# A change to a kernel

A Trainium2 kernel in raw Bass for eight cores. Each change is traced through the code before it is run; then its result is given, and at the end why.

## The inputs

From the reference program:

~~~python
D_MODEL = 1024
BATCH = 4
SEQ = 8192
DEPTH = 1
MIX_WIDTH = D_MODEL
POOL_WIDTH = MIX_WIDTH // 2
POOL_WINDOWS = (2, 4, 8, 16)
N_POOL_GROUPS = len(POOL_WINDOWS)
POOL_GROUP_DIM = POOL_WIDTH // N_POOL_GROUPS
ATTN_WIDTH = MIX_WIDTH - POOL_WIDTH
HEAD_DIM = 64
N_HEADS = ATTN_WIDTH // HEAD_DIM
DILATED_PATTERNS = ((128, 1), (512, 4), (2048, 16))
BLOCK = 128
N_BUCKETS = 32
MAX_DISTANCE = 2048
D_FF = 4 * D_MODEL
NORM_EPS = 1e-6
NEG_INF = -1e30
def setup_inputs(seed: int = 0) -> dict:
    key = jax.random.key(seed)
    ks = jax.random.split(key, 12)
    f32 = jnp.float32
    nrm = lambda k, shape, scale: jax.random.normal(k, shape, f32) * scale
    return {
        "x": nrm(ks[0], (BATCH, SEQ, D_MODEL), 1.0),
        "mix_norm_g": 1.0 + nrm(ks[1], (D_MODEL,), 0.02),
        "w_in": nrm(ks[2], (D_MODEL, POOL_WIDTH + 3 * ATTN_WIDTH), D_MODEL ** -0.5),
        "pool_w": nrm(ks[3], (N_POOL_GROUPS, POOL_GROUP_DIM, POOL_GROUP_DIM), POOL_GROUP_DIM ** -0.5),
        "pool_scale": 1.0 + nrm(ks[4], (POOL_WIDTH,), 0.02),
        "q_norm_g": 1.0 + nrm(ks[5], (HEAD_DIM,), 0.02),
        "k_norm_g": 1.0 + nrm(ks[6], (HEAD_DIM,), 0.02),
        "rel_bias": nrm(ks[7], (N_BUCKETS, N_HEADS), 0.1),
        "w_out": nrm(ks[8], (MIX_WIDTH, D_MODEL), MIX_WIDTH ** -0.5),
        "mlp_norm_g": 1.0 + nrm(ks[9], (D_MODEL,), 0.02),
        "w_up": nrm(ks[10], (D_MODEL, D_FF), D_MODEL ** -0.5),
        "w_down": nrm(ks[11], (D_FF, D_MODEL), D_FF ** -0.5),
    }
~~~

## The kernel

This version passes the check below. Parts that the changes do not touch are left out, as marked.

~~~python
import math
import numpy as np
import concourse.bass as bass
import concourse.mybir as mybir
from concourse.bass_utils import run_bass_kernel_spmd
F32 = mybir.dt.float32
BF16 = mybir.dt.bfloat16
ALU = mybir.AluOpType
AF = mybir.ActivationFunctionType
NCORES = 8
D = 1024
SEQ = 8192
NOWN = 4096
CH = 2048
NCTX = 3 * CH
NBLK = NCTX // 512
DFF = 4096
EPS = 1e-6
NEG = -30000.0
DILS = (1, 4, 16)
POOLW = (2, 4, 8, 16)
NW = 14
def _bucket(n):
    if n < 16:
        return n
    d_f = np.float32(max(n, 1))
    val = np.log(d_f / np.float32(16)) / np.float32(math.log(2048 / 16)) * np.float32(16)
    return min(16 + int(np.int32(val)), 31)
# ... lines 29 to 44 left out
def _host_consts(half):
    oh, mk = _bias_consts()
    invc = np.zeros((128, 64), np.float32)
    for g, w in enumerate(POOLW):
        for r in range(4):
            for il in range(4):
                invc[:, g * 16 + r * 4 + il] = 1.0 / (min(4 * il + r + 1, w) if half == 0 else w)
    hv = np.full((128, 64), 1.0 if half == 1 else 0.0, np.float32)
    return dict(c_oh=oh, c_mk=mk, c_id=np.eye(128, dtype=np.float32), c_invc=invc, c_hv=hv)
class Plan:
    def __init__(self):
        self.steps = []
        self.total = {}
        self.n = {}
        self.banks = list(range(8))
        self.zs = []
        self.ev_end = {}
        self.open = set()
    def count(self, name):
        i = self.n.get(name, 0)
        self.n[name] = i + 1
        return i
    def bump(self, sem, by=1):
        v = self.total.get(sem, 0)
        self.total[sem] = v + by
        return v
    def bank(self, b=None):
        if b is None:
            b = next(x for x in self.banks if x not in self.open)
        self.banks.remove(b)
        self.banks.append(b)
        return b, self.bump("mb%d" % b)
    def add(self, kind, **k):
        k["kind"] = kind
        self.steps.append(k)
        return k
    def join(self, names):
        self.steps.append(dict(kind="JOIN", totals={n: self.total[n] for n in names if n in self.total}))
def x_load(P, b):
    if b:
        P.bump("x_ld%d" % (b % 3), 32)
    P.add("XL", b=b, free_mm=P.n.get("mm_end%d" % (b - 3), 0))
def x_square(P, b, s, eng):
    P.add("XQ", b=b, s=s, eng=eng, n=P.bump("x_sq_" + eng))
def x_sum(P, b, sq):
    bank, use = P.bank()
    P.bump("x_on")
    P.bump("x_rs")
    P.add("XO", b=b, bank=bank, use=use, sq=sq, free=P.ev_end.get(b - 2))
def x_column(P, b):
    P.bump("x_dg")
    P.bump("x_rt")
    P.add("XT", b=b)
def w_load(P, what):
    P.add("WL", what=what, mm=P.total.get("mm", 0))
def w_fold(P, what, kts):
    for kt in kts:
        P.add("WF", what=what, kt=kt, n=P.bump("ws_" + what))
def proj_group(P, pend, b, what, e):
    own = b >= 4
    bank, use = P.bank(e if b == 0 and what == "k" else None)
    mm = P.bump("mm")
    k = dict(b=b, what=what, e=e, bank=bank, use=use, mm=mm)
    P.ev_end[b] = (bank, use)
    if what in ("q", "k"):
        k.update(z=P.count("z"), zn=P.bump("z_mul_" + what), raw_free=P.zs[-4] if len(P.zs) >= 4 else None)
        P.zs.append((what, k["zn"]))
    elif what == "u":
        if own and e == 0:
            P.bump("u_carry")
    P.add("G", **k)
    if what in ("q", "k"):
        pend.append([1, lambda: square_qk(P, k)])
        pend.append([3, lambda: finish_qk(P, k)])
    elif what == "v" and e == 3:
        P.bump("vst", 16)
        uses = [(s["bank"], s["use"]) for s in P.steps if s["kind"] == "G" and s["b"] == b and s["what"] == "v"]
        P.add("VS", b=b, uses=uses)
    elif what == "u" and e == 3 and own:
        uses = [(s["bank"], s["use"]) for s in P.steps if s["kind"] == "G" and s["b"] == b and s["what"] == "u"]
        pend.append([1, lambda: window_a(P, b, 0, uses)])
        pend.append([2, lambda: window_b(P, b, 0, 0)])
        pend.append([2, lambda: window_b(P, b, 0, 1)])
        for g in range(2):
            pend.append([3 + g, lambda g=g: pool_out(P, b, g)])
            pend.append([4 + g, lambda g=g: pool_mix(P, b, g)])
        pend.append([4, lambda: window_a(P, b, 1, uses)])
        for o in range(4):
            pend.append([5 + o, lambda o=o: window_b(P, b, 1, o)])
        for g in range(2, 4):
            pend.append([7 + g, lambda g=g: pool_out(P, b, g)])
            pend.append([8 + g, lambda g=g: pool_mix(P, b, g)])
def square_qk(P, k):
    P.bump("z_sq")
    P.add("ZQ", z=k["z"], bank=k["bank"], use=k["use"])
def finish_qk(P, k):
    z = k["z"]
    bank, use = P.bank()
    P.bump("k_bones")
    P.bump("k_rs")
    P.bump("zst%d" % (z % 5), 16)
    P.add("ZB", z=z, zn=k["zn"], bank=bank, use=use, what=k["what"], e=k["e"], b=k["b"], rs_free=P.zs[z - 2] if z >= 2 else None)
def window_a(P, b, half, uses):
    P.add("WA", b=b, half=half, uses=uses, at=P.bump("w_a", 2), free_wb=P.total.get("w_b", 0), free_up=P.total.get("u_pool", 0))
def window_b(P, b, half, o):
    P.add("WB", b=b, half=half, o=o, at=P.bump("w_b"), w_a=P.total["w_a"], free_up=P.total.get("u_pool", 0))
def pool_out(P, b, g):
    edge = b == 4
    k = dict(b=b, g=g, edge=edge, i=P.bump("u_pool"), w_a=P.total["w_a"], w_b=P.total["w_b"])
    if edge:
        k["edge_n"] = P.bump("u_edge", 2)
    P.add("UP", **k)
def pool_mix(P, b, g):
    bank, use = P.bank()
    i = P.bump("u_mm")
    P.bump("ust%d" % (i % 2), 16)
    P.add("UM", b=b, g=g, i=i, bank=bank, use=use)
def tick(pend):
    for d in pend:
        d[0] -= 1
    while True:
        due = [d for d in pend if d[0] <= 0]
        if not due:
            return
        d = due[0]
        pend.remove(d)
        d[1]()
OWN_ORDER = "u0 q0 u1 u2 q1 u3 v0 q2 v1 q3 v2 k0 v3 k1 k2 k3".split()
HALO_ORDER = "k0 v0 k1 v1 k2 v2 k3 v3".split()
LAST_ORDER = "q0 k0 v0 q1 k1 v1 q2 k2 v2 q3 k3 v3 u0 u1 u2 u3".split()
FIRST_ORDER = "k0 k1 k2 k3 v0 v1 v2 v3".split()
def block_thunks(P, pend, b, sq_next):
    order = LAST_ORDER if b >= 10 else OWN_ORDER if b >= 4 else (["u0", "u1", "u2", "u3"] if b == 3 else []) + (HALO_ORDER if b else FIRST_ORDER)
    n = len(order)
    at = {}
    def put(frac, f):
        at.setdefault(min(n - 1, int(n * frac)), []).append(f)
    if b + 2 < NBLK and b:
        put(0, lambda: x_load(P, b + 2))
    if b == 0:
        put(0.4, lambda: w_fold(P, "v", range(8)))
    if b in (1, 2):
        what = "uq"[b - 1]
        put(0, lambda: w_load(P, what))
        for s in range(4):
            put(0.55 + 0.12 * s, lambda s=s: w_fold(P, what, (2 * s, 2 * s + 1)))
    if b + 1 < NBLK:
        for s in range(4):
            put(0.25 + 0.1 * s, lambda s=s: x_square(P, b + 1, s, sq_next))
        put(0.75, lambda: x_sum(P, b + 1, sq_next))
        put(0.9, lambda: x_column(P, b + 1))
    def thunk(i):
        proj_group(P, pend, b, order[i][0], int(order[i][1]))
        for f in at.get(i, ()):
            f()
        tick(pend)
        if i == n - 1:
            P.n["mm_end%d" % b] = P.total["mm"]
    return [lambda i=i: thunk(i) for i in range(n)]
def table_first(P):
    uses = [P.bank() for _ in range(3)]
    P.bump("f_mm", 3)
    P.bump("fd_st", 16)
    P.add("TF", uses=uses)
def table_load(P, pw):
    P.bump("hk_ld%d" % pw, 16)
    P.add("TH", pw=pw)
def table_exp(P, pw, hg):
    P.bump("t_exp")
    P.add("TM", pw=pw, hg=hg)
def convert(P):
    i = P.count("conv")
    P.bump("conv_o" if i < 2 else "conv_u" if i < 10 else "conv_d%d" % (i - 10), 16)
    P.add("CONV", i=i)
def unit_list():
    units = [(2, -1, [(2 * i, 0), (2 * i + 1, 0)]) for i in range(8)]
    for g in range(4):
        units += [(0, g, [(0, 4 * g), (0, 4 * g + 1)]), (0, g, [(0, 4 * g + 2), (0, 4 * g + 3)])]
        units += [(1, g, [(0, g), (1, g)]), (1, g, [(2, g), (3, g)])]
    return units
UNITS = unit_list()
def pair_loads(P, c, j):
    pi = (c - 1) * 4 + j
    kl_free = (pi - 1) * 48 if pi >= 2 else 0
    out = [(kl_free, "KL", dict(c=c, j=j, slot=pi % 2, use=pi // 2, free=kl_free))]
    for hh in range(2):
        H = 2 * pi + hh
        fr = 24 * (H - 1) if pi else 0
        out.append((fr, "QL", dict(c=c, j=j, hh=hh, free=fr)))
    first = (pi - 1) * 48 + 24
    out.append((first + 8 if pi else 0, "VL2", dict(c=c, j=j, use=pi, free=first + 8 if pi else 0)))
    for g in range(-1, 4):
        fr = first + 8 + 4 * (min(g + 1, 3) + 1)
        out.append((fr if pi else 0, "VL1", dict(c=c, j=j, g=g, use=pi, free=fr if pi else 0)))
    return out
def emit_load(P, kind, k):
    if kind == "KL":
        P.bump("kl%d" % k["slot"], 16)
        k["stores"] = {n: P.total[n] for n in ("zst0", "zst1", "zst2", "zst3", "zst4")}
    elif kind == "QL":
        P.bump("ql%d" % k["hh"], 16)
        k["stores"] = {n: P.total[n] for n in ("zst0", "zst1", "zst2", "zst3", "zst4")}
    elif kind == "VL2":
        P.bump("vl2", 32)
        k["stores"] = {"vst": P.total["vst"]}
    else:
        P.bump("vl1_%d" % (k["g"] + 1), 32)
        k["stores"] = {"vst": P.total["vst"]}
    P.add(kind, **k)
PROJ_SEMS = ("x_ld0 x_ld1 x_ld2 x_sq_act x_sq_pool x_on x_rs x_dg x_rt mm u_carry u_pool u_edge u_mm ust0 ust1 w_a w_b "
             "z_sq k_bones k_rs z_mul_q z_mul_k zst0 zst1 zst2 zst3 zst4 vst").split()
def attention(P, pend, loads, fill, conv_at):
    n = 2 * 8 * 24
    fill = list(fill)
    for idx in range(0, n + 2, 2):
        for i in ((idx, idx + 1) if idx < n else ()):
            H, s = i // 24, i % 24
            p, g, blocks = UNITS[s]
            c, j, hh = 1 + H // 8, (H % 8) // 2, H % 2
            bank = 2 + i % 2
            use = P.bump("mb%d" % bank)
            P.bump("sc")
            P.bump("p_mul")
            P.add("S", c=c, i=i, H=H, s=s, p=p, blocks=blocks, j=j, hh=hh, bank=bank, use=use)
        while fill and fill[0][0] <= idx + 1:
            fill.pop(0)[1]()
        if idx in conv_at:
            convert(P)
        tick(pend)
        tick(pend)
        for i in ((idx - 2, idx - 1) if idx >= 2 else ()):
            H, s = i // 24, i % 24
            p, g, blocks = UNITS[s]
            c, j, hh = 1 + H // 8, (H % 8) // 2, H % 2
            P.bump("pv")
            P.add("PV", c=c, i=i, H=H, s=s, p=p, blocks=blocks, j=j, hh=hh,
                  sums=None if i else [P.total["mb%d" % b] for b in range(4, 8)])
            if s >= 8 and s % 4 == 3:
                on = P.bump("o_ln")
                P.bump("o_cp")
                P.add("ON", H=H, hh=hh, g=g, i=i, on=on, pair=H // 2)
                if hh:
                    def ex(H=H, j=j, c=c, g=g, on=on):
                        y = P.bump("o_ex")
                        P.bump("y_mul")
                        P.bump("yst%d" % (y % 2), 16)
                        P.add("OY", pair=H // 2, j=j, c=c, g=g, y=y, on=on)
                    pend.append([2, ex])
            for ld in [x for x in loads if x[0] <= i + 1 and (x[2]["c"] == 1 or P.n.get("kv_end"))]:
                loads.remove(ld)
                emit_load(P, ld[1], ld[2])
    while pend:
        tick(pend)
    assert not fill
def spread(fill, start, end):
    return [(start + int((end - start) * i / len(fill)), f) for i, f in enumerate(fill)]
def mlp_items():
    items = [("o", 0, m, 0) for m in range(8)] + [("n", 0, 0, 0)] + [("-", 0, 0, 0)] * 8
    for B in range(8):
        items += [("u", B, f, 0) for f in range(32)]
        for gi in range(32):
            items.append(("d", B, gi // 4, gi % 4))
            if B < 7:
                if gi < 16 and gi % 2 == 0:
                    items.append(("o", B + 1, gi // 2, 0))
                if gi == 20:
                    items.append(("n", B + 1, 0, 0))
    return items
ITEMS = mlp_items()
TILES = [it for it in ITEMS if it[0] in "oud"]
TILE_AT = {it: w for w, it in enumerate(TILES)}
def load_weight(P):
    w = P.count("lw")
    if w < len(TILES):
        P.bump("wr%d" % (w % NW), 16)
        P.add("LW", wt=w, tile=TILES[w])
def first_weights(P):
    for _ in range(NW):
        load_weight(P)
def load_mix(P, B):
    P.bump("mix_ld", 16)
    P.add("LM", B=B, stores={n: P.total[n] for n in ("ust0", "ust1", "yst0", "yst1")},
          free=TILE_AT[("o", B - 1, 7, 0)] + 1 if B else 0)
def load_resid(P, B):
    P.bump("xr_ld%d" % (B % 2), 16)
    P.add("XR", B=B)
def mlp_item(P, it):
    what, B, m, q = it
    if what == "-":
        return
    if what == "n":
        bank, use = P.bank()
        P.bump("c_on")
        P.bump("c_rs")
        P.bump("c_nm", 8)
        P.add("CN", B=B, bank=bank, use=use)
        return
    w = TILE_AT[it]
    P.bump("wc")
    if what == "o":
        bank, use = P.bank()
        P.bump("c_sq")
        P.add("CO", B=B, m=m, wt=w, bank=bank, use=use, ct_free=TILE_AT[("u", B - 1, 31, 0)] + 1 if B else 0)
    elif what == "u":
        bank, use = P.bank()
        P.bump("ff")
        P.add("CU", B=B, f=m, wt=w, u=P.count("u"), bank=bank, use=use, ff_free=TILE_AT[("d", B - 1, 7, 3)] + 1 if B else 0)
        if B < 7 and m == 4:
            load_resid(P, B + 1)
        if B < 7 and m == 28:
            load_mix(P, B + 1)
    else:
        if q == 0:
            P.d_bank = P.bank()
            P.open.add(P.d_bank[0])
        bank, use = P.d_bank
        if q == 3:
            P.open.discard(bank)
            P.banks.remove(bank)
            P.banks.append(bank)
            P.bump("st%d" % ((B % 2) * 8 + m), 16)
        P.add("CD", B=B, m=m, q=q, wt=w, bank=bank, use=use)
    load_weight(P)
def make_plan():
    P = Plan()
    pend = []
# ... lines 371 to 376 left out
    P.add("GJ")
    P.banks = [4, 5, 6, 7, 0, 1, 2, 3]
    x_sum(P, 0, "act")
    x_column(P, 0)
    for b in range(4):
        for i, t in enumerate(block_thunks(P, pend, b, "act")):
            t()
            if b == 3 and i == 8:
                table_first(P)
    tab = [lambda pw=pw: table_load(P, pw) for pw in range(6)]
    tab += [lambda pw=pw, hg=hg: table_exp(P, pw, hg) for pw in range(6) for hg in range(2)]
    for b in range(4, 8):
        for i, t in enumerate(block_thunks(P, pend, b, "act" if b < 7 else "pool")):
            t()
            if tab and i % 3 == 1:
                tab.pop(0)()
            if i == 12 and b in (5, 7):
                convert(P)
    for t in tab:
        t()
    while pend:
        tick(pend)
    loads = [ld for c in (1, 2) for j in range(4) for ld in pair_loads(P, c, j)]
    for ld in [x for x in loads if x[0] == 0]:
        loads.remove(ld)
        emit_load(P, ld[1], ld[2])
    P.banks = [b for b in P.banks if b < 2]
    def kv_end():
        P.n["kv_end"] = 1
    def joined():
        P.join(PROJ_SEMS)
        first_weights(P)
        load_resid(P, 0)
    proj = [t for b in range(8, 12) for t in block_thunks(P, pend, b, "pool")]
    for t in proj[:16]:
        t()
    items = [lambda it=it: mlp_item(P, it) for it in ITEMS]
    cut = ITEMS.index(("u", 3, 20, 0))
    fill = spread(proj[16:], 0, 180)
    fill += [(172, kv_end), (192, joined), (194, lambda: load_mix(P, 0))] + spread(items[:cut], 198, 386)
    fill.sort(key=lambda x: x[0])
    attention(P, pend, loads, fill, tuple(range(6, 150, 18)) + tuple(range(152, 232, 10)))
    P.banks += [2, 3]
    for t in items[cut:]:
        t()
    return P
def build():
    nc = bass.Bass("TRN2", target_bir_lowering=False)
    def din(name, shape, dt=F32):
        return nc.dram_tensor(name, list(shape), dt, kind="ExternalInput").ap()
    xT = din("xT", [NBLK, 128, 8 * 512])
# ... lines 428 to 443 left out
    out = nc.dram_tensor("out", [8, 8, 128, 512], F32, kind="ExternalOutput").ap()
    wo_bf = nc.dram_tensor("wo_bf", [2, 128, 4096], BF16).ap()
    wup_bf = nc.dram_tensor("wup_bf", [8, 128, 4096], BF16).ap()
    wdn_bf = nc.dram_tensor("wdn_bf", [8, 128, 4096], BF16).ap()
    fd = nc.dram_tensor("fd", [8, 1536], F32).ap()
    ksc = nc.dram_tensor("ksc", [4, 128, NCTX], BF16).ap()
    qsc = nc.dram_tensor("qsc", [4, 128, NOWN], BF16).ap()
    vsc = nc.dram_tensor("vsc", [4, NCTX, 192], BF16).ap()
    mixs = nc.dram_tensor("mixs", [8, 128, NOWN], BF16).ap()
    def sb(name, shape, dt):
        return nc.alloc_sbuf_tensor(name, list(shape), dt)
    ARENA = 210432
# ... lines 456 to 461 left out
    ps = nc.alloc_psum_tensor("ps", [128, 8 * 512], F32)
    def bank(i):
        return ps[:, i * 512:(i + 1) * 512]
    class Carver:
        def __init__(self, at=0):
            self.at = at
        def take(self, nbytes, dt=BF16):
            a = arena[:, self.at // 2:(self.at + nbytes) // 2]
            self.at += nbytes
            assert self.at <= ARENA, self.at
            return a if dt == BF16 else a.bitcast(F32)
    invc = small[:, 0:64]
    pscale = small[:, 64:68]
# ... lines 475 to 483 left out
    A = Carver()
    winv = A.take(32768).rearrange("p (u k e) -> p u k e", u=4, k=8)
    aT = [A.take(8192).rearrange("p (k t) -> p k t", k=8) for _ in range(3)]
    xsq = A.take(8192).rearrange("p (k t) -> p k t", k=8)
    rstd = [A.take(2048, F32) for _ in range(2)]
    raw = [A.take(2048, F32) for _ in range(4)]
    sq = [A.take(1024) for _ in range(3)]
    rsqk = [A.take(2048, F32) for _ in range(2)]
    zs = [A.take(1024) for _ in range(5)]
    diag = A.take(2048, F32).rearrange("p (e t) -> p e t", e=4)
    identf = A.take(512, F32)
    vs = A.take(6144).rearrange("p (j r d) -> p j r d", j=4, r=4)
    ub = A.take(8448, F32).rearrange("p (g r c) -> p g r c", g=4, r=4)
    ubf = ub.rearrange("p g r c -> p g (r c)")
    l1 = A.take(4224, F32).rearrange("p (g r c) -> p g r c", g=2, r=4)
    l1f = l1.rearrange("p g r c -> p g (r c)")
    l2 = A.take(4224, F32).rearrange("p (g r c) -> p g r c", g=2, r=4)
    pooled = [A.take(1024) for _ in range(2)]
    us = [A.take(1024) for _ in range(2)]
    C_END = A.at
    tabs = A.take(12288)
    tabv = tabs.rearrange("p (n w q) -> p n w q", n=24, w=2)
    mark = A.at
    Kr = [A.take(8192).rearrange("p (w t) -> p w t", w=2) for _ in range(2)]
    qr = [A.take(4096) for _ in range(2)]
# ... lines 509 to 511 left out
    PT = [A.take(1024) for _ in range(4)]
    num = A.take(8192, F32)
    rden = A.take(8192, F32)
    ys = [A.take(1024) for _ in range(2)]
    T = Carver(mark)
    ohs = T.take(6144, F32)[0:32, :]
    mks = T.take(6144, F32)[0:8, :]
    fs = T.take(6144, F32)[0:8, :]
    rb = T.take(32, F32)[0:32, :]
    wst = [T.take(16384, F32).rearrange("p (k e) -> p k e", k=8) for _ in range(2)]
    hk = [T.take(4096, F32).rearrange("p (h q) -> p h q", h=8) for _ in range(6)]
    C = Carver()
    wring = [C.take(2048).rearrange("p (k c) -> p k c", k=8) for _ in range(NW)]
    cT = C.take(8192).rearrange("p (k t) -> p k t", k=8)
    ffT = C.take(32768).rearrange("p (f t) -> p f t", f=32)
    hT = [C.take(16384, F32).rearrange("p (m t) -> p m t", m=8) for _ in range(2)]
    mixb = C.take(8192).rearrange("p (k t) -> p k t", k=8)
    rl = [C.take(2048, F32) for _ in range(2)]
    rstc = C.take(2048, F32)
    assert C.at <= C_END, C.at
    class Once:
        def __init__(self, e):
            self.e = e
            self.passed = {}
        def wait_ge(self, sem, value):
            if self.passed.get(sem.name, 0) < value:
                self.passed[sem.name] = value
                self.e.wait_ge(sem, value)
    P = make_plan()
    names = sorted(set(P.total) | {"ld_act", "ld_pool", "g_mix", "idn", "eps", "gq", "hvc", "v_ones", "xp0", "xp1", "xp2", "xp3",
                                   "wl_k0", "wl_k1", "wl_k2", "wl_k3", "wl_v0", "wl_v1", "wl_v2", "wl_v3", "wl_u", "wl_q", "q_zero"})
    S = {n: nc.alloc_semaphore(name=n) for n in names}
    def r4(ap):
        return ap.rearrange("p (r a) -> p r a", r=4)
    def qcols(t, p, r, n):
        if p == 0:
            v = t.rearrange("p (b r a) -> p b r a", b=4, r=4)
            return v[:, n // 4, :, 32 * (n % 4):32 * (n % 4) + 32]
        if p == 1:
            return t[:, 512 * n + 128 * r:512 * n + 128 * r + 128]
        v = t.rearrange("p (b c) -> p b c", b=4)
        o = 128 * (r % 4) + r // 4
        return v[:, :, o:o + 125:4]
    def kcols(t, p, r, n):
        o = 128 * DILS[p] * n + r
        return t[:, o:o + 127 * DILS[p] + 1:DILS[p]]
    def vstat(p, r, n, wh, hh):
        n = n - 1 + wh
        if p == 2:
            t = X2[:, wh, r, :]
        else:
            t = X1[:, n + 1, :] if p == 0 else X1[:, 17 + 4 * (n + 1) + r, :]
        return t[:, 64 * hh:64 * hh + 128]
    def pe(e):
        ew = Once(e)
        ew.wait_ge(S["eps"], 5)
        for k in P.steps:
# ... lines 569 to 603 left out
            elif kind == "ZB":
                ew.wait_ge(S["z_sq"], k["z"] + 1)
                if k["use"]:
                    ew.wait_ge(S["mb%d" % k["bank"]], k["use"])
                e.matmul(bank(k["bank"]), lhsT=bones[:], rhs=sq[k["z"] % 3], start=True, stop=True).then_inc(S["k_bones"], 1)
            elif kind == "UM":
                ew.wait_ge(S["ld_pool"], 16)
# ... lines 611 to 706 left out
    def act(e):
        ew = Once(e)
# ... lines 709 to 720 left out
        for k in P.steps:
# ... lines 722 to 739 left out
            elif kind == "ZQ":
                z = k["z"]
                ew.wait_ge(S["mb%d" % k["bank"]], k["use"] + 1)
                if z >= 3:
                    ew.wait_ge(S["k_bones"], z - 2)
                e.activation(out=sq[z % 3], in_=raw[z % 4], func=AF.Square).then_inc(S["z_sq"], 1)
            elif kind == "ZB":
                z = k["z"]
                ew.wait_ge(S["k_bones"], z + 1)
                if k["rs_free"]:
                    ew.wait_ge(S["z_mul_" + k["rs_free"][0]], k["rs_free"][1] + 1)
                e.activation(out=rsqk[z % 2], in_=bank(k["bank"]), func=AF.Ln, scale=1.0 / 64, bias=eps_t).then_inc(S["mb%d" % k["bank"]], 1)
                ew.wait_ge(S["mb%d" % k["bank"]], k["use"] + 1)
                e.activation(out=rsqk[z % 2], in_=rsqk[z % 2], func=AF.Exp, scale=-0.5).then_inc(S["k_rs"], 1)
            elif kind == "UM":
                i = k["i"]
# ... lines 756 to 759 left out
            elif kind == "TM":
# ... lines 761 to 768 left out
                else:
                    src = bass.AP(src.tensor, src.offset + 127, [list(src.ap[0]), [128, 4], [-1, 128]])
                e.activation(out=dst, in_=src, func=AF.Exp).then_inc(S["t_exp"], 1)
            elif kind == "S":
                i, b = k["i"], k["bank"]
# ... lines 774 to 808 left out
    def dve(e):
        ew = Once(e)
# ... lines 811 to 818 left out
        for k in P.steps:
# ... lines 820 to 839 left out
            elif kind == "G":
                b, what, ei, bk = k["b"], k["what"], k["e"], k["bank"]
                if what != "v":
                    ew.wait_ge(S["x_rs"], b + 1)
                    ew.wait_ge(S["mm"], k["mm"] + 1)
                if what == "u":
                    if ei == 0 and b >= 4:
                        if b > 4:
                            ew.wait_ge(S["u_pool"], 4 * (b - 4))
                        e.tensor_copy(out=ub[:, :, :, 0:4], in_=ub[:, :, :, 128:132]).then_inc(S["u_carry"], 1)
                    if b >= 4:
                        ew.wait_ge(S["u_carry"], b - 3)
                        e.tensor_tensor(out=ub[:, ei, :, 4:132], in0=r4(bank(bk)), in1=r4(rstd[b % 2]), op=ALU.mult).then_inc(S["mb%d" % bk], 1)
                    else:
                        e.tensor_tensor(out=ub[:, ei, :, 128:132], in0=bank(bk)[:, 0:16].rearrange("p (r c) -> p r c", r=4),
                                        in1=r4(rstd[b % 2])[:, :, 124:128], op=ALU.mult).then_inc(S["mb%d" % bk], 1)
                elif what == "v":
                    ew.wait_ge(S["x_rt"], b + 1)
                    ew.wait_ge(S["mm"], k["mm"] + 1)
                    if b and ei == 0:
                        ew.wait_ge(S["vst"], 16 * b)
                    if ei == 0 and b == 0:
                        ew.wait_ge(S["hvc"], 16)
                        hva = bass.AP(hvt.tensor, hvt.offset, [list(hvt.ap[0]), [0, 4], [0, 4], [1, 64]])
                        e.tensor_copy(out=vs[:, :, :, 64:128], in_=hva).then_inc(S["v_ones"], 1)
                    elif ei == 0 and b == 4:
                        e.memset(vs[:, :, :, 64:128], 1.0).then_inc(S["v_ones"], 1)
                    dst = vs[:, :, ei, :].rearrange("p j (t d) -> p j t d", t=3)[:, :, 0:3:2, :]
                    e.tensor_scalar(out=dst, in0=bank(bk).rearrange("p (j t d) -> p j t d", j=4, t=2), scalar1=rtok[b % 2][:, ei:ei + 1],
                                    scalar2=None, op0=ALU.mult).then_inc(S["mb%d" % bk], 1)
                else:
                    if k["raw_free"]:
                        ew.wait_ge(S["z_mul_" + k["raw_free"][0]], k["raw_free"][1] + 1)
                    e.tensor_tensor(out=raw[k["z"] % 4], in0=bank(bk), in1=rstd[b % 2], op=ALU.mult).then_inc(S["mb%d" % bk], 1)
            elif kind == "ZB":
                z = k["z"]
                if k["what"] == "q":
                    if not z_first:
                        ew.wait_ge(S["ld_act"], 144)
                        e.scalar_tensor_tensor(out=gq_s, in0=gq_s, scalar=0.125, in1=gk_s, op0=ALU.mult, op1=ALU.mult).then_inc(S["gq"], 1)
                        z_first.append(z)
                    ew.wait_ge(S["gq"], 1)
                    ew.wait_ge(S["k_rs"], z + 1)
                    if z >= 5:
                        ew.wait_ge(S["zst%d" % (z % 5)], 16 * (z // 5))
                    e.scalar_tensor_tensor(out=zs[z % 5], in0=raw[z % 4], scalar=gq_s, in1=rsqk[z % 2],
                                           op0=ALU.mult, op1=ALU.mult).then_inc(S["z_mul_q"], 1)
            elif kind == "WA":
                g0 = 2 * k["half"]
                for (bk, use) in k["uses"]:
                    ew.wait_ge(S["mb%d" % bk], use + 1)
                if k["free_up"]:
# ... lines 892 to 897 left out
            elif kind == "UP":
                i, g, b = k["i"], k["g"], k["b"]
                src = (l1[:, 0], l2[:, 1], l1[:, 0], l2[:, 1])[g]
                dst = r4(pooled[i % 2])
                ew.wait_ge(S["w_b"], k["w_b"])
                ew.wait_ge(S["w_a"], k["w_a"])
                if i >= 2:
                    ew.wait_ge(S["u_mm"], i - 1)
                t = e.scalar_tensor_tensor(out=dst, in0=src[:, :, 4:132], scalar=1.0 / POOLW[g], in1=ub[:, g, :, 4:132],
                                           op0=ALU.mult, op1=ALU.subtract)
                if not k["edge"]:
                    t.then_inc(S["u_pool"], 1)
                else:
# ... lines 911 to 915 left out
                    ew.wait_ge(S["u_edge"], k["edge_n"] + 2)
                    e.tensor_tensor(out=dst[:, :, 0:4], in0=t16.rearrange("p (r c) -> p r c", r=4), in1=ub[:, g, :, 4:8],
                                    op=ALU.subtract).then_inc(S["u_pool"], 1)
            elif kind == "TF":
                for i, (b, use) in enumerate(k["uses"]):
                    ew.wait_ge(S["f_mm"], i + 1)
                    e.tensor_tensor(out=fs[:, i * 512:(i + 1) * 512], in0=bank(b)[0:8, :],
                                    in1=mks[:, i * 512:(i + 1) * 512], op=ALU.add).then_inc(S["mb%d" % b], 1)
            elif kind == "TM" and k["pw"] == 0 and k["hg"] == 1:
                ew.wait_ge(S["fd_st"], 16)
                e.memset(qr[0][64:128, :], 0.0).then_inc(S["q_zero"], 1)
# ... lines 927 to 965 left out
    def pool(e):
        ew = Once(e)
        e.dma_start(out=hvt, in_=c_hv).then_inc(S["hvc"], 16)
        for k in P.steps:
# ... lines 970 to 993 left out
            elif kind == "ZB":
                z = k["z"]
                if k["what"] == "k":
                    ew.wait_ge(S["k_rs"], z + 1)
                    if z >= 5:
                        ew.wait_ge(S["zst%d" % (z % 5)], 16 * (z // 5))
                    e.tensor_tensor(out=zs[z % 5].rearrange("p (a r) -> p r a", r=4), in0=r4(raw[z % 4]), in1=r4(rsqk[z % 2]),
                                    op=ALU.mult).then_inc(S["z_mul_k"], 1)
            elif kind == "WB":
                o = k["o"]
                ew.wait_ge(S["w_a"], k["w_a"])
                if k["at"]:
                    ew.wait_ge(S["w_b"], k["at"])
                if k["free_up"]:
                    ew.wait_ge(S["u_pool"], k["free_up"])
# ... lines 1009 to 1034 left out
    def sp(e):
        ew = Once(e)
        for what in "kv":
# ... lines 1038 to 1040 left out
        for k in P.steps:
            kind = k["kind"]
            if kind == "WL":
                what = k["what"]
                ew.wait_ge(S["ws_" + ("k" if what == "u" else "v")], 8)
                ew.wait_ge(S["mm"], k["mm"])
                e.dma_start(out=wst["uq".index(what)].rearrange("p k e -> p (k e)"),
                            in_=w_in["uqkv".index(what)]).then_inc(S["wl_" + what], 16)
            elif kind == "VS":
                b = k["b"]
                for (bk, use) in k["uses"]:
                    ew.wait_ge(S["mb%d" % bk], use + 1)
                ew.wait_ge(S["v_ones"], 1 if b < 4 else 2)
                dst = vsc[:, b * 512:(b + 1) * 512, :].rearrange("j (i r) d -> i j (r d)", r=4)
                e.dma_start(out=dst, in_=vs.rearrange("p j r d -> p j (r d)")).then_inc(S["vst"], 16)
            elif kind == "ZB":
                z, b, j = k["z"], k["b"], k["e"]
                ew.wait_ge(S["z_mul_" + k["what"]], k["zn"] + 1)
                dst = ksc[j, :, b * 512:(b + 1) * 512] if k["what"] == "k" else qsc[j, :, (b - 4) * 512:(b - 3) * 512]
                e.dma_start(out=dst, in_=zs[z % 5]).then_inc(S["zst%d" % (z % 5)], 16)
            elif kind == "UM":
                i, b = k["i"], k["b"]
                ew.wait_ge(S["mb%d" % k["bank"]], k["use"] + 1)
                e.dma_start(out=mixs[k["g"], :, (b - 4) * 512:(b - 3) * 512], in_=us[i % 2]).then_inc(S["ust%d" % (i % 2)], 16)
            elif kind == "TF":
                for b, use in k["uses"]:
                    ew.wait_ge(S["mb%d" % b], use + 1)
                e.dma_start(out=fd, in_=fs).then_inc(S["fd_st"], 16)
            elif kind == "TH":
                pw = k["pw"]
                ew.wait_ge(S["fd_st"], 16)
                e.dma_start(out=hk[pw], in_=bass.AP(fd.tensor, pw * 256 + 1, [[1, 128], [1536, 8], [1, 128]])).then_inc(S["hk_ld%d" % pw], 16)
            elif kind == "KL":
                c, j, slot = k["c"], k["j"], k["slot"]
                ew.wait_ge(S["t_exp"], 12)
                for n, v in k["stores"].items():
                    ew.wait_ge(S[n], v)
                if k["free"]:
                    ew.wait_ge(S["sc"], k["free"])
                e.dma_start(out=Kr[slot], in_=ksc[j, :, (c - 1) * CH:(c + 1) * CH].rearrange("p (w t) -> p w t", w=2)).then_inc(S["kl%d" % slot], 16)
            elif kind == "QL":
                c, j, hh = k["c"], k["j"], k["hh"]
                ew.wait_ge(S["t_exp"], 12)
                ew.wait_ge(S["q_zero"], 2)
                for n, v in k["stores"].items():
                    ew.wait_ge(S[n], v)
                if k["free"]:
# ... lines 1088 to 1090 left out
            elif kind == "VL2":
                c, j = k["c"], k["j"]
                for n, v in k["stores"].items():
                    ew.wait_ge(S[n], v)
                if k["free"]:
# ... lines 1096 to 1099 left out
            elif kind == "VL1":
                c, j, g = k["c"], k["j"], k["g"]
                for n, v in k["stores"].items():
                    ew.wait_ge(S[n], v)
                if k["free"]:
# ... lines 1105 to 1116 left out
            elif kind == "JOIN":
                for n, v in k["totals"].items():
                    ew.wait_ge(S[n], v)
            elif kind == "LM":
                for n, v in k["stores"].items():
                    ew.wait_ge(S[n], v)
                if k["free"]:
                    ew.wait_ge(S["wc"], k["free"])
                e.dma_start(out=mixb, in_=mixs[:, :, k["B"] * 512:(k["B"] + 1) * 512].rearrange("k p t -> p k t")).then_inc(S["mix_ld"], 16)
            elif kind == "XR":
                B = k["B"]
# ... lines 1128 to 1150 left out
        for i in range(16):
            ew.wait_ge(S["st%d" % i], P.total["st%d" % i])
    sqbase = {k["b"]: k["n"] for k in P.steps if k["kind"] == "XQ" and k["s"] == 0}
    with nc.allow_non_contiguous_dma(reason="small constant loads"), nc.Block() as block:
# ... lines 1155 to 1160 left out
_NC_CACHE = {}
# ... lines 1162 to 1199 left out
~~~

## The check

Each version is built for the chip and then run in the instruction-level simulator with its race detector on. The run must end, and the outputs must be finite and agree with the reference within bounds. A version can fail by a data race, a semaphore race, a deadlock, NaN or inf, wrong values, a read of memory that it has not written, or a refusal by the build. The simulator fills memory that was never written with NaN and refuses most reads of bytes that still belong to an earlier tile. The race detector takes semaphore waits and drains, with what follows from them, as order. Queue order serves between TensorE's matmuls and transposes, except in the row-tile case below; on another engine it does not order a compute instruction's write after an earlier compute instruction's read, whatever the distance. It also counts as data races, when nothing orders them, two engines on one PSUM bank and 32-partition quadrant, reads included; two matmuls from different row tiles of one tiling mode into one bank and quadrant; and two Pool instructions in which different Q7 cores both read or both write the same 16 partitions, the cores being counted from each operand's start partition. A wait on an engine's compute instruction covers its earlier compute instructions. Most reads of SBUF or PSUM bytes last written under another tensor's name are refused, padding included.

## Change 1, to the kernel above

~~~diff
--- before.py
+++ after.py
@@ -100,6 +100,10 @@
 def w_fold(P, what, kts):
     for kt in kts:
         P.add("WF", what=what, kt=kt, n=P.bump("ws_" + what))
+POOL_GROUPS = (1, 2, 2, 3, 5, 4, 6, 4, 5, 6, 7, 8, 9, 11, 10, 12)
+POOL_PAIRS = (1, 1, 1, 2, 3, 2, 3, 2, 3, 3, 3, 3, 5, 6, 5, 6)
+def vs_buffer(b):
+    return b % 2 if b < 8 else 0
 def proj_group(P, pend, b, what, e):
     own = b >= 4
     bank, use = P.bank(e if b == 0 and what == "k" else None)
@@ -112,28 +116,33 @@
     elif what == "u":
         if own and e == 0:
             P.bump("u_carry")
+    if what == "v":
+        k["vs_free"] = P.total.get("vst%d" % vs_buffer(b), 0)
     P.add("G", **k)
     if what in ("q", "k"):
         pend.append([1, lambda: square_qk(P, k)])
-        pend.append([3, lambda: finish_qk(P, k)])
+        pend.append([2 if P.n.get("pairs") else 3, lambda: finish_qk(P, k)])
     elif what == "v" and e == 3:
-        P.bump("vst", 16)
+        vb = vs_buffer(b)
+        P.bump("vst%d" % vb, 16)
         uses = [(s["bank"], s["use"]) for s in P.steps if s["kind"] == "G" and s["b"] == b and s["what"] == "v"]
-        P.add("VS", b=b, uses=uses)
+        P.add("VS", b=b, vb=vb, uses=uses)
     elif what == "u" and e == 3 and own:
         uses = [(s["bank"], s["use"]) for s in P.steps if s["kind"] == "G" and s["b"] == b and s["what"] == "u"]
-        pend.append([1, lambda: window_a(P, b, 0, uses)])
-        pend.append([2, lambda: window_b(P, b, 0, 0)])
-        pend.append([2, lambda: window_b(P, b, 0, 1)])
+        late = POOL_PAIRS if P.n.get("pairs") else POOL_GROUPS
+        at = iter(late)
+        pend.append([next(at), lambda: window_a(P, b, 0, uses)])
+        pend.append([next(at), lambda: window_b(P, b, 0, 0)])
+        pend.append([next(at), lambda: window_b(P, b, 0, 1)])
         for g in range(2):
-            pend.append([3 + g, lambda g=g: pool_out(P, b, g)])
-            pend.append([4 + g, lambda g=g: pool_mix(P, b, g)])
-        pend.append([4, lambda: window_a(P, b, 1, uses)])
+            pend.append([next(at), lambda g=g: pool_out(P, b, g)])
+            pend.append([next(at), lambda g=g: pool_mix(P, b, g)])
+        pend.append([next(at), lambda: window_a(P, b, 1, uses)])
         for o in range(4):
-            pend.append([5 + o, lambda o=o: window_b(P, b, 1, o)])
+            pend.append([next(at), lambda o=o: window_b(P, b, 1, o)])
         for g in range(2, 4):
-            pend.append([7 + g, lambda g=g: pool_out(P, b, g)])
-            pend.append([8 + g, lambda g=g: pool_mix(P, b, g)])
+            pend.append([next(at), lambda g=g: pool_out(P, b, g)])
+            pend.append([next(at), lambda g=g: pool_mix(P, b, g)])
 def square_qk(P, k):
     P.bump("z_sq")
     P.add("ZQ", z=k["z"], bank=k["bank"], use=k["use"])
@@ -174,7 +183,7 @@
 LAST_ORDER = "q0 k0 v0 q1 k1 v1 q2 k2 v2 q3 k3 v3 u0 u1 u2 u3".split()
 FIRST_ORDER = "k0 k1 k2 k3 v0 v1 v2 v3".split()
 def block_thunks(P, pend, b, sq_next):
-    order = LAST_ORDER if b >= 10 else OWN_ORDER if b >= 4 else (["u0", "u1", "u2", "u3"] if b == 3 else []) + (HALO_ORDER if b else FIRST_ORDER)
+    order = LAST_ORDER if b == 7 or b >= 10 else OWN_ORDER if b >= 4 else (["u0", "u1", "u2", "u3"] if b == 3 else []) + (HALO_ORDER if b else FIRST_ORDER)
     n = len(order)
     at = {}
     def put(frac, f):
@@ -197,7 +206,8 @@
         proj_group(P, pend, b, order[i][0], int(order[i][1]))
         for f in at.get(i, ()):
             f()
-        tick(pend)
+        if not P.n.get("pairs"):
+            tick(pend)
         if i == n - 1:
             P.n["mm_end%d" % b] = P.total["mm"]
     return [lambda i=i: thunk(i) for i in range(n)]
@@ -246,13 +256,13 @@
         k["stores"] = {n: P.total[n] for n in ("zst0", "zst1", "zst2", "zst3", "zst4")}
     elif kind == "VL2":
         P.bump("vl2", 32)
-        k["stores"] = {"vst": P.total["vst"]}
+        k["stores"] = {n: P.total[n] for n in ("vst0", "vst1")}
     else:
         P.bump("vl1_%d" % (k["g"] + 1), 32)
-        k["stores"] = {"vst": P.total["vst"]}
+        k["stores"] = {n: P.total[n] for n in ("vst0", "vst1")}
     P.add(kind, **k)
 PROJ_SEMS = ("x_ld0 x_ld1 x_ld2 x_sq_act x_sq_pool x_on x_rs x_dg x_rt mm u_carry u_pool u_edge u_mm ust0 ust1 w_a w_b "
-             "z_sq k_bones k_rs z_mul_q z_mul_k zst0 zst1 zst2 zst3 zst4 vst").split()
+             "z_sq k_bones k_rs z_mul_q z_mul_k zst0 zst1 zst2 zst3 zst4 vst0 vst1").split()
 def attention(P, pend, loads, fill, conv_at):
     n = 2 * 8 * 24
     fill = list(fill)
@@ -271,7 +281,6 @@
         if idx in conv_at:
             convert(P)
         tick(pend)
-        tick(pend)
         for i in ((idx - 2, idx - 1) if idx >= 2 else ()):
             H, s = i // 24, i % 24
             p, g, blocks = UNITS[s]
@@ -289,7 +298,7 @@
                         P.bump("y_mul")
                         P.bump("yst%d" % (y % 2), 16)
                         P.add("OY", pair=H // 2, j=j, c=c, g=g, y=y, on=on)
-                    pend.append([2, ex])
+                    pend.append([1, ex])
             for ld in [x for x in loads if x[0] <= i + 1 and (x[2]["c"] == 1 or P.n.get("kv_end"))]:
                 loads.remove(ld)
                 emit_load(P, ld[1], ld[2])
@@ -385,22 +394,19 @@
                 table_first(P)
     tab = [lambda pw=pw: table_load(P, pw) for pw in range(6)]
     tab += [lambda pw=pw, hg=hg: table_exp(P, pw, hg) for pw in range(6) for hg in range(2)]
+    loads = [ld for c in (1, 2) for j in range(4) for ld in pair_loads(P, c, j)]
     for b in range(4, 8):
         for i, t in enumerate(block_thunks(P, pend, b, "act" if b < 7 else "pool")):
             t()
-            if tab and i % 3 == 1:
+            if tab and i % 2 == 1:
                 tab.pop(0)()
-            if i == 12 and b in (5, 7):
+            if (b, i) in ((4, 8), (5, 2), (5, 10), (6, 2), (6, 10)):
                 convert(P)
-    for t in tab:
-        t()
-    while pend:
-        tick(pend)
-    loads = [ld for c in (1, 2) for j in range(4) for ld in pair_loads(P, c, j)]
-    for ld in [x for x in loads if x[0] == 0]:
-        loads.remove(ld)
-        emit_load(P, ld[1], ld[2])
-    P.banks = [b for b in P.banks if b < 2]
+            if b == 7 and i == 14:
+                assert not tab
+                for ld in [x for x in loads if x[0] == 0]:
+                    loads.remove(ld)
+                    emit_load(P, ld[1], ld[2])
     def kv_end():
         P.n["kv_end"] = 1
     def joined():
@@ -408,14 +414,16 @@
         first_weights(P)
         load_resid(P, 0)
     proj = [t for b in range(8, 12) for t in block_thunks(P, pend, b, "pool")]
-    for t in proj[:16]:
+    for t in proj[:6]:
         t()
+    P.banks = [b for b in P.banks if b < 2]
+    P.n["pairs"] = 1
     items = [lambda it=it: mlp_item(P, it) for it in ITEMS]
     cut = ITEMS.index(("u", 3, 20, 0))
-    fill = spread(proj[16:], 0, 180)
-    fill += [(172, kv_end), (192, joined), (194, lambda: load_mix(P, 0))] + spread(items[:cut], 198, 386)
+    fill = spread(proj[6:], 0, 160)
+    fill += [(154, kv_end), (176, joined), (186, lambda: load_mix(P, 0))] + spread(items[:cut], 190, 386)
     fill.sort(key=lambda x: x[0])
-    attention(P, pend, loads, fill, tuple(range(6, 150, 18)) + tuple(range(152, 232, 10)))
+    attention(P, pend, loads, fill, tuple(range(4, 144, 14)) + (206, 222, 238))
     P.banks += [2, 3]
     for t in items[cut:]:
         t()
@@ -492,7 +500,7 @@
     zs = [A.take(1024) for _ in range(5)]
     diag = A.take(2048, F32).rearrange("p (e t) -> p e t", e=4)
     identf = A.take(512, F32)
-    vs = A.take(6144).rearrange("p (j r d) -> p j r d", j=4, r=4)
+    vs = [A.take(6144).rearrange("p (j r d) -> p j r d", j=4, r=4)]
     ub = A.take(8448, F32).rearrange("p (g r c) -> p g r c", g=4, r=4)
     ubf = ub.rearrange("p g r c -> p g (r c)")
     l1 = A.take(4224, F32).rearrange("p (g r c) -> p g r c", g=2, r=4)
@@ -519,6 +527,8 @@
     fs = T.take(6144, F32)[0:8, :]
     rb = T.take(32, F32)[0:32, :]
     wst = [T.take(16384, F32).rearrange("p (k e) -> p k e", k=8) for _ in range(2)]
+    vs.append(T.take(6144).rearrange("p (j r d) -> p j r d", j=4, r=4))
+    T.at = mark + 26656
     hk = [T.take(4096, F32).rearrange("p (h q) -> p h q", h=8) for _ in range(6)]
     C = Carver()
     wring = [C.take(2048).rearrange("p (k c) -> p k c", k=8) for _ in range(NW)]
@@ -856,15 +866,16 @@
                 elif what == "v":
                     ew.wait_ge(S["x_rt"], b + 1)
                     ew.wait_ge(S["mm"], k["mm"] + 1)
-                    if b and ei == 0:
-                        ew.wait_ge(S["vst"], 16 * b)
-                    if ei == 0 and b == 0:
+                    vb = vs_buffer(b)
+                    if k["vs_free"]:
+                        ew.wait_ge(S["vst%d" % vb], k["vs_free"])
+                    if ei == 0 and b < 2:
                         ew.wait_ge(S["hvc"], 16)
                         hva = bass.AP(hvt.tensor, hvt.offset, [list(hvt.ap[0]), [0, 4], [0, 4], [1, 64]])
-                        e.tensor_copy(out=vs[:, :, :, 64:128], in_=hva).then_inc(S["v_ones"], 1)
-                    elif ei == 0 and b == 4:
-                        e.memset(vs[:, :, :, 64:128], 1.0).then_inc(S["v_ones"], 1)
-                    dst = vs[:, :, ei, :].rearrange("p j (t d) -> p j t d", t=3)[:, :, 0:3:2, :]
+                        e.tensor_copy(out=vs[vb][:, :, :, 64:128], in_=hva).then_inc(S["v_ones"], 1)
+                    elif ei == 0 and b in (4, 5):
+                        e.memset(vs[vb][:, :, :, 64:128], 1.0).then_inc(S["v_ones"], 1)
+                    dst = vs[vb][:, :, ei, :].rearrange("p j (t d) -> p j t d", t=3)[:, :, 0:3:2, :]
                     e.tensor_scalar(out=dst, in0=bank(bk).rearrange("p (j t d) -> p j t d", j=4, t=2), scalar1=rtok[b % 2][:, ei:ei + 1],
                                     scalar2=None, op0=ALU.mult).then_inc(S["mb%d" % bk], 1)
                 else:
@@ -1050,9 +1061,9 @@
                 b = k["b"]
                 for (bk, use) in k["uses"]:
                     ew.wait_ge(S["mb%d" % bk], use + 1)
-                ew.wait_ge(S["v_ones"], 1 if b < 4 else 2)
+                ew.wait_ge(S["v_ones"], min(b + 1, 2) if b < 4 else min(b - 1, 4))
                 dst = vsc[:, b * 512:(b + 1) * 512, :].rearrange("j (i r) d -> i j (r d)", r=4)
-                e.dma_start(out=dst, in_=vs.rearrange("p j r d -> p j (r d)")).then_inc(S["vst"], 16)
+                e.dma_start(out=dst, in_=vs[k["vb"]].rearrange("p j r d -> p j (r d)")).then_inc(S["vst%d" % k["vb"]], 16)
             elif kind == "ZB":
                 z, b, j = k["z"], k["b"], k["e"]
                 ew.wait_ge(S["z_mul_" + k["what"]], k["zn"] + 1)
@@ -1069,6 +1080,8 @@
             elif kind == "TH":
                 pw = k["pw"]
                 ew.wait_ge(S["fd_st"], 16)
+                ew.wait_ge(S["ws_u"], 8)
+                ew.wait_ge(S["ws_q"], 8)
                 e.dma_start(out=hk[pw], in_=bass.AP(fd.tensor, pw * 256 + 1, [[1, 128], [1536, 8], [1, 128]])).then_inc(S["hk_ld%d" % pw], 16)
             elif kind == "KL":
                 c, j, slot = k["c"], k["j"], k["slot"]
~~~

### Trace

**1. The hunks, in order.**
- a: adds the delay tables `POOL_GROUPS` and `POOL_PAIRS`, and `vs_buffer(b)`.
- b: `proj_group` records `vs_free`. `vst` splits into `vst0`/`vst1`. `finish_qk` is delayed 2 ticks in pairs mode. The window/pool steps take their delays from the tables.
- c: block 7 uses `LAST_ORDER`.
- d: no tick per projection thunk once `pairs` is set.
- e: V loads and `PROJ_SEMS` use `vst0 vst1`.
- f: attention ticks once per pair, and `ex` has delay 1.
- g: `make_plan` pops tables on odd i, moves the conversions, emits the first loads at block 7, i = 14, removes the drain `while pend: tick(pend)`, runs only six thunks of block 8 before attention, and moves the fill positions.
- h: `vs` becomes a list. `vs[1]` lies in the T region, and `hk` restarts at `mark + 26656`.
- i: DVE's v branch, SP's `VS`, and `TH` with waits on `ws_u` and `ws_q`.

**2. Hunk h, bytes.** From `mark`: `ohs`, `mks` and `fs` take 18432, and `rb` brings it to 18464. `wst[0]` ends at 34848 and `wst[1]` at 51232, so `vs[1]` is 51232..57376. `hk` is 26656 + 6·4096 = 51232, so it ends exactly where `vs[1]` begins. Does `hk` overwrite staging still in use? It covers the tail of `wst[0]` and all of `wst[1]`. `TH` now waits `ws_u` ≥ 8 and `ws_q` ≥ 8, the last folds out of both. The u and q loads into `wst` themselves waited on the k and v folds. That closes the overlay. The T region now ends at 57376, below the old 75808.

**3. `vs` in blocks 0 to 7.** Even blocks use slot 0 and odd blocks slot 1. `vs_free` is read before the bump: 0 for blocks 0 and 1, 16 for 2 and 3, 32 for 4 and 5, 48 for 6 and 7. Slot 0 goes on in block 8 with 64. The ones column is written at b = 0, 1 (copy of `hvt` after `hvc` ≥ 16) and at b = 4, 5 (memset). `v_ones` therefore reaches 1, 2, 3, 4. The store waits `min(b + 1, 2)`: 1, 2, 2, 2, then `min(b - 1, 4)`: 3, 4, 4, 4. Every store waits for its own ones, and every rewrite waits for its own slot's stores. The memset and copy are SBUF operands on VectorE, which is legal.

**4. `vs[1]` under the attention tiles.** `Kr` and `qr` take 24576 bytes. By the indices of `vstat`, X1 has 37 blocks and X2 has 32, at 384 B each: 26496, to 51072. The remaining left-out allocation can hold at most 78336 − 51072 − (4096 + 8192 + 8192 + 2048) = 4736 bytes, so `PT[0]` starts between 51072 and 55808, inside or across `vs[1]`. Who waits for block 7's store, `vst1` ≥ 64? Only VL2/VL1 and JOIN do. KL and QL wait the `zst` semaphores and `t_exp`, and the first S needs only K and Q loads. No unchanged line can name `vst1`, since the name is new. The Trainium skill states that two DMAs on one queue are not ordered in completion, so a finished `zst` store proves nothing about `VS`. An unordered write of `PT[0]` against that store's read is a plausible data race once attention begins. Which engine writes `PT`, and with which other waits, is in left-out lines.

**5. Table and conversion counts.** `tab` holds 6 + 12 = 18 items. Odd i gives 8 pops per 16-thunk block: 8 in block 4, 8 in block 5, 2 in block 6. The assertion at block 7 holds. Conversions: 5 in blocks 4 to 6, `range(4, 144, 14)` gives 4..130, ten values, plus 3: 18, as before (2 + 8 + 8). Loads at block 7, i = 14: `LAST_ORDER` has k3 at 10 and v3 at 11. `finish_qk` of k3 fires at i = 12, so all its store totals exist.

**6. Delays within an `OWN_ORDER` block.** u3 is thunk 5. A delay of d fires at thunk 4 + d, because the tick follows the append in the same thunk. `POOL_GROUPS` gives: WA0 1; WB 2, 2; UP0 3, UM0 5, UP1 4, UM1 6; WA1 4; WB 5, 6, 7, 8; UP2 9, UM2 11; UP3 10, UM3 12. UP1 stands before WA1 in the list, so at tick 4 it is emitted first and WA1's `free_up` counts it. UP2 waits `u_mm` ≥ 1 (UM0, tick 5) and UP3 `u_mm` ≥ 2 (UM1, tick 6), both emitted earlier. UP3 fires at thunk 14, before the next block's u0. For blocks 4, 5 and 6 the order holds.

**7. Block 7, the new order.** In `LAST_ORDER` u0..u3 are thunks 12..15. The window steps are appended at thunk 15, the last one, and one tick follows. Only WA0 (delay 1) is emitted in block 7. Before the change, block 7 was `OWN_ORDER`, and after the loop `while pend: tick(pend)` emitted everything left. That drain is now removed. So UP0 to UP3 of block 7 fall into block 8: delays 3, 4, 9, 10 give thunks 1, 2, 7, 8, or later since pairs mode starts after thunk 5.

Does block 8's start need them? `block_thunks` gives block 8 `OWN_ORDER`, since only `b == 7 or b >= 10` takes the other. Its first thunk is u0, and DVE's G branch for `ei == 0` runs `ew.wait_ge(S["u_pool"], 4 * (b - 4))`, that is 16. Blocks 4, 5 and 6 give 12 increments. The missing four come from `then_inc(S["u_pool"], 1)` in DVE's own `UP` steps of block 7, which stand behind this wait in DVE's stream.

**8. Can anything else raise `u_pool`?** `pool_out` is the only bump, and the printed `UP` branch under `dve` is what increments it. For an edge block (b = 4) the increment is also DVE's. `Once` skips a wait only for a value already passed, and DVE's largest earlier one, at block 7's u0, is 12. Each engine runs `P.steps` in order, so G(u0, b = 8), added in block 8's thunk 0, precedes UP0, added by the tick of thunk 1 at the earliest. DVE waits for its own later instructions and never leaves. This does not depend on timing.

**9. Blocks 9 to 11.** Block 8's u3 is thunk 5, the last before `pairs` is set, and block 9's u3 comes well before block 10's u0 at its thunk 12. Blocks 10 and 11 both have u at the end, with twelve thunks between. Only the junction of `LAST_ORDER` block 7 with `OWN_ORDER` block 8 fails.

**10. Does the race of step 4 come first?** With DVE stopped at u0 of block 8, the raw of q0 in block 8 is never written. ScalarE's ZQ for it waits `mb` ≥ `use + 1`, which DVE would increment, and that ZQ precedes every S step in the plan. ScalarE therefore stops before the first attention exponent, and `PT[0]` is not written.

**11. Weighing.** The stall at `u_pool` ≥ 16 is certain on every schedule and is met before attention begins. The possible race on `vs[1]` lies behind it. Nothing found in blocks 0 to 7 should fail earlier. The forecast is a deadlock.

Verdict before the run: it deadlocks (chance of passing: 3 in 100).

### Result

The version deadlocked.

~~~text
DeadlockException: Deadlock detected!
simulate(): machine quiescent with 5 timeline(s) still parked — deadlock:
  Core 0: DVE waits for an instruction of its own.
  Core 0: DVE is stuck at I-17230 (EventSemaphore, just before kernel.py:859): u_pool (Sem173) is 12 and must be >= 16. DVE I-17240 (TensorScalarPtr, kernel.py:917) would add 1, but comes 10 instructions after this wait, on the same engine; 19 more instructions would add to it.
  Core 0: PE is stuck at I-1303 (EventSemaphore, just before kernel.py:624): u_pool (Sem173) is 12 and must be >= 13. DVE I-17240 (TensorScalarPtr, kernel.py:917) would add 1, but comes 10 instructions after I-17230, where DVE is stuck; 19 more instructions would add to it.
  Core 0: ACT is stuck at I-14126 (EventSemaphore, just before kernel.py:755): mb3 (Sem137) is 21 and must be >= 22. DVE I-17236 (TensorTensor, kernel.py:884) would add 1, but comes 6 instructions after I-17230, where DVE is stuck; 244 more instructions would add to it.
  Core 0: SP is stuck at I-20285 (EventSemaphore, just before kernel.py:1075): mb4 (Sem138) is 22 and must be >= 23. ACT I-14130 (Activation, kernel.py:769) would add 1, but comes 4 instructions after I-14126, where ACT is stuck.
  Core 0: PL is stuck at I-19790 (EventSemaphore, just before kernel.py:1029): w_a (Sem185) is 14 and must be >= 16. DVE I-17245 (TensorTensor, kernel.py:905) would add 1, but comes 15 instructions after I-17230, where DVE is stuck; 17 more instructions would add to it.
~~~

## Trying a fix

Steps 7 and 8 found this fault. DVE I-17230 is block 8's `ei == 0` wait for `u_pool` 16, which stands at 12. I-17240 is the first of block 7's four missing UP increments, queued behind it. PE, ACT, SP and PL wait on what DVE holds back. The drain must return before block 8. KL also gains `vst1`, for step 4.

~~~diff
--- before.py
+++ after.py
@@ -251,5 +251,5 @@
     if kind == "KL":
         P.bump("kl%d" % k["slot"], 16)
-        k["stores"] = {n: P.total[n] for n in ("zst0", "zst1", "zst2", "zst3", "zst4")}
+        k["stores"] = {n: P.total[n] for n in ("zst0", "zst1", "zst2", "zst3", "zst4", "vst1")}
     elif kind == "QL":
         P.bump("ql%d" % k["hh"], 16)
@@ -408,4 +408,6 @@
                     loads.remove(ld)
                     emit_load(P, ld[1], ld[2])
+    while pend:
+        tick(pend)
     def kv_end():
         P.n["kv_end"] = 1
~~~

The drain places all four UP steps of block 7 before block 8's `u0`, so DVE raises `u_pool` to 16 before it waits. Block 7 keeps `LAST_ORDER` and its early loads. KL waits only for stores already in the plan, so it adds no cycle, and scores that depend on K then follow block 7's read of `vs[1]`. The remaining risk is a hidden fault in the shortened attention schedule, whose left-out lines cannot be checked. Chance of passing: 77 in 100.

The patched version passed the check.

The run confirms that the restored drain cures the deadlock; the patched version was not run on a chip. Draining puts all of block 7's remaining pool steps before block 8's projections in every engine's stream. That includes UM2 and UM3, which come after UP3 by their delays and which u0's wait does not need; by the code, a drain that ends at UP3 would suffice for that wait, though no run tried it. The `vst1` wait adds order, and no run tested it alone, so its need is not proven. The rest of the change stays.

## Why change 1 failed

The rule comes from the code and the message: an in-order engine cannot pass a wait that only its own later instruction satisfies. Before change 1, `OWN_ORDER` placed block 7's `UP3` at thunk 14, and the drain emptied `pend` besides. A chip would hang too: the Trainium skill calls VectorE strict FIFO and lists unsatisfiable waits as a cause of hangs.

The trace in hindsight. The forecast was right. Step 7 decided it, and step 8 showed where the missing increments stand. The recount agrees: the message's 1 plus 19 further increments match four `UP` steps in each of blocks 7 to 11. Step 10's early stop of ScalarE fits ACT stuck on `mb3`.

Step 4 goes too far in one sentence, that a finished `zst` store proves nothing about `VS`. The Trainium skill (DMA: Bandwidth & Descriptors) says that within one queue of one DMA engine a later descriptor's completion does guarantee that an earlier one has finished reading; its write may still be outstanding. The `zst` stores of q3 and k3 of block 7 follow its `VS` on SP's queue, and `KL` and `QL` wait for them. Both kinds of store have 128 partitions and so run on all 16 DMA engines, so by this rule the `zst` waits already cover the read of `vs[1]` on a chip.

Step 4's possible race with the first write of `PT[0]` also rested on left-out lines. The first run stopped before attention, and the patched version makes `KL` wait for `vst1` as well. Its pass therefore does not tell whether the checker would have reported a race without that wait.

To carry over. When a change moves a producer group to the end of one block or removes a drain between blocks, check the next block's first wait on that group's semaphore: the increments it needs must stand earlier in the same engine's stream if that engine makes them.
